# A change to a kernel

A Trainium2 kernel in Tile. Each change is traced through the code before it is run; then its result is given, and at the end why.

## The inputs

From the reference program:

~~~python
D_MODEL = 1024
BATCH = 1
SEQ = 256
DEPTH = 2
GRID_W = 64
CTX_LEN = 256
MIX_WIDTH = 2 * D_MODEL
SSD_WIDTH = D_MODEL
SSD_HEAD_DIM = 64
SSD_HEADS = SSD_WIDTH // SSD_HEAD_DIM
SSD_GROUPS = 2
SSD_HPG = SSD_HEADS // SSD_GROUPS
SSD_STATE = 128
SSD_CHUNK = 128
CONV_K = 3
CONV_CH = SSD_WIDTH + 2 * SSD_GROUPS * SSD_STATE
GLA_HEADS = 4
GLA_V_WIDTH = MIX_WIDTH - SSD_WIDTH
GLA_K_WIDTH = GLA_V_WIDTH // 2
GLA_DK = GLA_K_WIDTH // GLA_HEADS
GLA_DV = GLA_V_WIDTH // GLA_HEADS
GLA_GATE_RANK = 16
GLA_GATE_NORM = 16.0
GLA_CHUNK = 64
D_FF = 4 * D_MODEL
EPS = 1e-6
IN_COLS = (2 * SSD_WIDTH + 2 * SSD_GROUPS * SSD_STATE + 2 * SSD_HEADS
           + 2 * GLA_K_WIDTH + 2 * GLA_V_WIDTH + 2 * GLA_GATE_RANK)
kernel_name = 'hybrid_ssd_gla_prefix_dit_block'
_drawn_inputs = setup_inputs
def setup_inputs(seed: int = 0) -> dict:
    key = jax.random.key(seed)
    ks = jax.random.split(key, 24)
    D = D_MODEL
    f32 = jnp.float32
    def nrm(k, shape, scale):
        return jax.random.normal(k, shape, f32) * scale
    dt0 = jnp.exp(jax.random.uniform(ks[10], (DEPTH, 2, SSD_HEADS), f32)
                  * (math.log(0.1) - math.log(0.001)) + math.log(0.001))
    return {
        'x': nrm(ks[0], (BATCH, SEQ, D), 1.0),
        'c': nrm(ks[1], (BATCH, D), 1.0),
        'ctx': nrm(ks[2], (BATCH, CTX_LEN, D), 1.0),
        'c_ctx': nrm(ks[3], (D,), 1.0),
        'w_ada': nrm(ks[4], (DEPTH, D, 6 * D), 0.5 * D ** -0.5),
        'b_ada': nrm(ks[5], (DEPTH, 6 * D), 0.02),
        'norm1_g': 1.0 + nrm(ks[6], (DEPTH, D), 0.02),
        'w_in': nrm(ks[7], (DEPTH, D, IN_COLS), D ** -0.5),
        'conv_w': nrm(ks[8], (DEPTH, CONV_K, CONV_K, CONV_CH), 1.0 / CONV_K),
        'conv_b': nrm(ks[9], (DEPTH, CONV_CH), 0.02),
        'dt_bias': dt0 + jnp.log(-jnp.expm1(-dt0)),
        'a_log': jnp.log(jax.random.uniform(ks[11], (DEPTH, 2, SSD_HEADS), f32, minval=1.0, maxval=16.0)),
        'd_skip': 1.0 + nrm(ks[12], (DEPTH, 2, SSD_HEADS), 0.02),
        'ssd_norm_g': 1.0 + nrm(ks[13], (DEPTH, SSD_WIDTH), 0.02),
        'gla_w2': nrm(ks[14], (DEPTH, 2, GLA_GATE_RANK, GLA_K_WIDTH), GLA_GATE_RANK ** -0.5),
        'gla_b2': nrm(ks[15], (DEPTH, 2, GLA_K_WIDTH), 0.02),
        'gla_norm_g': 1.0 + nrm(ks[16], (DEPTH, GLA_DV), 0.02),
        'w_out': nrm(ks[17], (DEPTH, MIX_WIDTH, D), MIX_WIDTH ** -0.5),
        'norm2_g': 1.0 + nrm(ks[18], (DEPTH, D), 0.02),
        'w_ff1': nrm(ks[19], (DEPTH, D, D_FF), D ** -0.5),
        'w_ff2': nrm(ks[20], (DEPTH, D_FF, D), D_FF ** -0.5),
        'final_norm_g': 1.0 + nrm(ks[21], (D,), 0.02),
    }
def setup_inputs(seed=0):
    import zlib
    import numpy as np
    out = dict(_drawn_inputs(seed))
    spreads = {}
    factors = {'norm1_g': 4.978,
     'conv_b': 26.261,
     'd_skip': 200.0,
     'ssd_norm_g': 52.018,
     'gla_b2': 8.0,
     'gla_norm_g': 26.95,
     'norm2_g': 12.348,
     'final_norm_g': 20.732}
    for name, (base, spread) in spreads.items():
        noise = np.random.default_rng([zlib.crc32(name.encode()), seed]).standard_normal(out[name].shape)
        drawn = base * np.exp(spread * noise) if base else spread * noise
        out[name] = __import__('jax').numpy.asarray(drawn.astype(out[name].dtype))
    for name, factor in factors.items():
        out[name] = (out[name] * factor).astype(out[name].dtype)
    return out
~~~

## The kernel

This version passes the check below. Parts that the changes do not touch are left out, as marked.

~~~python
from contextlib import ExitStack
import concourse.bass as bass
import concourse.tile as tile
from concourse import mybir
from concourse.masks import make_identity
from concourse._compat import with_exitstack
F32 = mybir.dt.float32
BF16 = mybir.dt.bfloat16
F32R = mybir.dt.float32r
I32 = mybir.dt.int32
AF = mybir.ActivationFunctionType
ALU = mybir.AluOpType
PSUM = bass.MemoryType.PSUM
P = 128
D = 1024
KD = D // P
T = 512
EPS = 1e-6
C_Z, C_X, C_B, C_C, C_DT, C_Q, C_K, C_V, C_R, C_GA = (
    0, 1024, 2048, 2304, 2560, 2592, 3104, 3616, 4640, 5664)
@with_exitstack
def hybrid_kernel(ctx, tc, x, c, ctx_in, c_ctx, w_ada, b_ada, norm1_g, w_in, conv_w, conv_b,
# ... lines 23 to 25 left out
    V, S, G, PE = nc.vector, nc.scalar, nc.gpsimd, nc.tensor
    cp = ctx.enter_context(tc.tile_pool(name="cp", bufs=1))
    wp = ctx.enter_context(tc.tile_pool(name="wp", bufs=3))
    acc = ctx.enter_context(tc.tile_pool(name="acc", bufs=4, space=PSUM))
    spp = ctx.enter_context(tc.tile_pool(name="spp", bufs=4, space=PSUM))
    AHEAD = 700
    uid = [0]
    pool = [None]
    def nm(s):
        uid[0] += 1
        return f"{s}{uid[0]}"
    def spt():
        return spp.tile([P, 512], F32, tag="sp", name=nm("sp"))
    def act_(o, i, f, **kw):
        return S.activation(o, i, f, **kw)
    ident = cp.tile([P, P], F32, name="ident")
    make_identity(nc, ident)
    ones = cp.tile([P, 1], F32, name="ones")
    V.memset(ones, 1.0)
    mle_i = cp.tile([P, P], I32, name="mle_i")
    mge_i = cp.tile([P, P], I32, name="mge_i")
    mle = cp.tile([P, P], F32, name="mle")
    mge = cp.tile([P, P], F32, name="mge")
    for t_, sgn in ((mle_i, 1), (mle, 1), (mge_i, -1), (mge, -1)):
        G.memset(t_, 1)
        G.affine_select(t_, t_, pattern=[[sgn, P]], compare_op=ALU.is_ge, fill=0.0, base=0,
                        channel_multiplier=-sgn)
    m128 = cp.tile([P, 513], BF16, name="m128")
    m64 = cp.tile([P, 513], BF16, name="m64")
    for t_, s_ in ((m128, 128), (m64, 64)):
        V.memset(t_, 1.0)
        V.memset(t_[:, 0:513:s_], 0.0)
    sel = cp.tile([P, 48], F32R, name="sel")
    V.tensor_tensor(sel, ident[:, 0:48], ident[:, 64:112], op=ALU.add)
    comb = cp.tile([P, 2], F32, name="comb")
# ... lines 61 to 63 left out
    hT = cp.tile([P, KD, T], F32, name="hT")
    mods = [cp.tile([P, 48, 2], F32, name=f"mod{l}") for l in range(2)]
    gc1 = [cp.tile([P, KD, 2], F32, name=f"gc1_{l}") for l in range(2)]
    gc2 = [cp.tile([P, KD, 2], F32, name=f"gc2_{l}") for l in range(2)]
    cs = cp.tile([P, KD, 32], F32, name="cs")
    dtb = [cp.tile([48, 1], F32, name=f"dtb{l}") for l in range(2)]
    acol = [cp.tile([48, 1], F32, name=f"acol{l}") for l in range(2)]
    dsk = [cp.tile([P, 16], F32, name=f"dsk{l}") for l in range(2)]
    pA = cp.tile([P, P], F32, name="pA")
    pB = [cp.tile([P, 108], F32, name=f"pB{l}") for l in range(2)]
    pD = cp.tile([P, 84], F32, name="pD")
    with tc.tile_pool(name="st", bufs=1) as st:
        rD = st.tile([84, P], F32, name="rD")
# ... lines 77 to 85 left out
        for i in range(4):
            xt = st.tile([P, D], F32, name=f"xr{i}")
# ... lines 88 to 90 left out
        rA = st.tile([P, P], F32, name="rA")
# ... lines 92 to 94 left out
        rB = [st.tile([108, P], F32, name=f"rB{l}") for l in range(2)]
        for l in range(2):
            ld(rB[l], conv_w[l].rearrange("a b (f p) -> (a b f) p", p=P))
        dr = st.tile([P, 2, 2, 16], F32, name="dr")
        ld(dr, d_skip.unsqueeze(0).to_broadcast([P, 2, 2, 16]))
        for l in range(2):
# ... lines 101 to 107 left out
            V.tensor_scalar_mul(acol[l], acol[l], -1.0)
        def cols(dst, rows, n):
            ps = spt()
            PE.transpose(ps[:, 0:n], rows[0:n], ident[0:n, 0:n])
            V.tensor_copy(dst, ps[:, 0:n])
# ... lines 113 to 124 left out
    def bada(l, f):
        return pA[:, l * 48 + f:l * 48 + f + 1]
    cb_col = lambda l, f: pD[:, 16 + l * 12 + f:17 + l * 12 + f]
    sn_col = lambda l, f: pD[:, 40 + l * 8 + f:41 + l * 8 + f]
    b2_col = lambda l, d, h: pD[:, 56 + (l * 2 + d) * 4 + h:57 + (l * 2 + d) * 4 + h]
    fin_col = lambda f: pD[:, 72 + f:73 + f]
    gn_col = lambda l, f: pD[:, 80 + l * 2 + f:81 + l * 2 + f]
    cw_col = lambda l, ky, kx, f: pB[l][:, (ky * 3 + kx) * 12 + f:(ky * 3 + kx) * 12 + f + 1]
    def wraw(src, nk, ncol):
        raw = wp.tile([P, nk, ncol], F32, tag="wraw", name=nm("wr"))
        nc.sync.dma_start(raw, src.rearrange("(k p) c -> p k c", p=P))
        return raw
    def wsplit(raw, nk, ncol):
        hi = wp.tile([P, nk, ncol], F32R, tag="whi", name=nm("wh"))
        lo = wp.tile([P, nk, ncol], F32R, tag="wlo", name=nm("wl"))
        act_(hi, raw, AF.Copy)
        V.tensor_tensor(lo, raw, hi.bitcast(F32), op=ALU.subtract)
        return hi, lo
    def wblock(src, nk, ncol):
        with tc.high_priority(offset=AHEAD):
            return wsplit(wraw(src, nk, ncol), nk, ncol)
    def mm3(ps, a, b, start, stop):
        PE.matmul(ps, lhsT=a[0], rhs=b[0], start=start, stop=False)
        PE.matmul(ps, lhsT=a[0], rhs=b[1], start=False, stop=False)
        PE.matmul(ps, lhsT=a[1], rhs=b[0], start=False, stop=stop)
    def ada(l, blocks, rb=1):
        for b in blocks:
            ps = spt()
            for half in range(8 // rb):
                raw = pool[0].tile([P, rb, 512], F32, tag="t" if rb == 1 else "wada", name=nm("wa"))
                nc.sync.dma_start(raw, w_ada[l, half * rb * P:(half + 1) * rb * P, b * 512:b * 512 + 512]
                                  .rearrange("(k p) c -> p k c", p=P))
                for kk in range(rb):
                    k = half * rb + kk
                    j = k % 4
                    PE.matmul(ps[32 * j:32 * j + 32, :], lhsT=cs[:, k, :], rhs=raw[:, kk, :],
                              start=k < 4, stop=k >= 4, tile_position=(0, 32 * j))
            part = pool[0].tile([P, 512], F32, tag="t", name=nm("ada"))
            act_(part, ps, AF.Copy)
            p2 = spt()
            for i in range(4):
                PE.matmul(p2[:, 2 * i:2 * i + 2], lhsT=part[:, i * P:(i + 1) * P], rhs=comb,
                          start=True, stop=True)
            V.tensor_tensor(mods[l][:, b * 4:b * 4 + 4, :],
                            p2[:, 0:8].rearrange("p (a b) -> p a b", b=2),
                            pA[:, l * 48 + b * 4:l * 48 + b * 4 + 4].unsqueeze(2).to_broadcast([P, 4, 2]),
                            op=ALU.add)
    def gains(l, which):
        gc = (gc1, gc2)[which][l]
        s0 = 8 + 24 * which
        g0 = 96 + 16 * which + 8 * l
        V.scalar_tensor_tensor(gc, mods[l][:, s0:s0 + 8, :], 1.0,
                               pA[:, g0:g0 + 8].unsqueeze(2).to_broadcast([P, KD, 2]),
                               op0=ALU.add, op1=ALU.mult)
        return gc
    def rsqrt(src, n, mean, eps=EPS):
        v = cp.tile([P, n], F32, tag=f"rsv{n}", name=nm("rsv"), bufs=3)
        y = cp.tile([P, n], F32, tag=f"rsy{n}", name=nm("rsy"), bufs=3)
        t_ = cp.tile([P, n], F32, tag=f"rst{n}", name=nm("rst"), bufs=3)
        V.tensor_scalar(v, src, mean, eps, op0=ALU.mult, op1=ALU.add)
        act_(t_, v, AF.Ln)
        act_(y, t_, AF.Exp, scale=-0.5)
        V.tensor_tensor(t_, y, y, op=ALU.mult)
        V.tensor_tensor(t_, t_, v, op=ALU.mult)
        V.tensor_scalar(t_, t_, -0.5, 1.5, op0=ALU.mult, op1=ALU.add)
        V.tensor_tensor(y, y, t_, op=ALU.mult)
        return y
    def rms_stats(t0):
        n = (T - t0) // P
        ss = spt()
        for f in range(KD):
            sq = pool[0].tile([P, T], F32, tag="t", name=nm("sq"))
            act_(sq[:, t0:T], hT[:, f, t0:T], AF.Square)
            for i in range(n):
                PE.matmul(ss[:, i:i + 1], lhsT=sq[:, t0 + i * P:t0 + (i + 1) * P], rhs=ones,
                          start=f == 0 and i == 0, stop=f == KD - 1 and i == n - 1)
        return rsqrt(ss[:, 0:n], n, 1.0 / D)
    def segs(t0):
        return [(0, 256, 1), (256, 512, 0)] if t0 == 0 else [(256, 512, 0)]
    def norm_u(l, which, t0):
        y = rms_stats(t0)
        n = (T - t0) // P
        gc = gains(l, which)
        bc = spt()
        for i in range(n):
            PE.matmul(bc[:, t0 + i * P:t0 + (i + 1) * P], lhsT=y[:, i:i + 1].to_broadcast([P, P]),
                      rhs=ident, start=True, stop=True)
        u = []
        for f in range(KD):
            uh = pool[0].tile([P, T], F32R, tag="t", name=nm("uh"))
            ul = pool[0].tile([P, T], F32R, tag="t", name=nm("ul"))
            t_ = pool[0].tile([P, T], F32, tag="t", name=nm("nt"))
            V.tensor_tensor(t_[:, t0:T], hT[:, f, t0:T], bc[:, t0:T], op=ALU.mult)
            for a, b, v in segs(t0):
                V.tensor_scalar(t_[:, a:b], t_[:, a:b], gc[:, f, v:v + 1],
                                mods[l][:, 24 * which + f, v:v + 1], op0=ALU.mult, op1=ALU.add)
            act_(uh[:, t0:T], t_[:, t0:T], AF.Copy)
            V.tensor_tensor(ul[:, t0:T], t_[:, t0:T], uh[:, t0:T].bitcast(F32), op=ALU.subtract)
            u.append((uh, ul))
        return u
    def usl(u, k, a, b):
        return (u[k][0][:, a:b], u[k][1][:, a:b])
    def wsl(w, k, a, b):
        return (w[0][:, k, a:b], w[1][:, k, a:b])
    def proj_fm(w, u, c0, n, t0, evac, nk=KD):
        ncol = 256 if n % 256 == 0 else 128
        bk = 1024 // ncol
        for b in range(n // ncol):
            cc = c0 + b * ncol
            ws = [wblock(w[i * bk * P:(i + 1) * bk * P, cc:cc + ncol], bk, ncol) for i in range(nk // bk)]
            for f in range(ncol // P):
                ps = acc.tile([P, T], F32, tag="acc", name=nm("acc"))
                for k in range(nk):
                    mm3(ps[:, t0:T], wsl(ws[k // bk], k % bk, f * P, (f + 1) * P), usl(u, k, t0, T),
                        k == 0, k == nk - 1)
                with tc.high_priority(offset=AHEAD):
                    evac(b * (ncol // P) + f, ps)
    def proj_fk(w, u, c0, t0, evac, f0=0):
        pss = [acc.tile([P, T], F32, tag="acc", name=nm("acc")) for _ in range(4)]
        for b in range(4):
            wb = wblock(w[b * 2 * P:(b + 1) * 2 * P, c0:c0 + 512], 2, 512)
            for kk in range(2):
                k = b * 2 + kk
                for f in range(4):
                    mm3(pss[f][:, t0:T], wsl(wb, kk, f * P, (f + 1) * P), usl(u, k, t0, T), k == 0, k == KD - 1)
        for f in range(4):
            with tc.high_priority(offset=AHEAD):
                evac(f0 + f, pss[f])
    def proj_tm(w, u, c0, t0, evac):
        tl = list(range(t0 // P, 4))
        pss = {i: acc.tile([P, T], F32, tag="acc", name=nm("acc")) for i in tl}
        for b in range(4):
            wb = wblock(w[b * 2 * P:(b + 1) * 2 * P, c0:c0 + 512], 2, 512)
            for i in tl:
                for kk in range(2):
                    k = b * 2 + kk
                    mm3(pss[i], usl(u, k, i * P, (i + 1) * P), wsl(wb, kk, 0, 512), k == 0, k == KD - 1)
        for i in tl:
            with tc.high_priority(offset=AHEAD):
                evac(i, pss[i])
    def small(l, u):
        wv = w_in[l].rearrange("(k p) c -> p k c", p=P)
        w2 = mp.tile([112, 512], F32, tag="w2", name=nm("w2"), bufs=1)
        ps = acc.tile([P, T], F32, tag="acc", name=nm("acc"))
        for b in range(2):
            raw = wp.tile([P, 4, 112], F32, tag="wraw", name=nm("wr"))
# ... lines 271 to 281 left out
        ga = mp.tile([112, T], F32, tag="ga", name=nm("ga"), bufs=1)
        act_(ga[64:112], ps[64:112], AF.Copy)
        sA = mp.tile([112, T], F32, tag="t", name=nm("sA"))
        sB = mp.tile([112, T], F32, tag="t", name=nm("sB"))
        t1 = mp.tile([48, T], F32, tag="t", name=nm("t1"))
        t2 = mp.tile([48, T], F32, tag="t", name=nm("t2"))
        ahl = mp.tile([112, T], F32R, tag="ahl", name=nm("ahl"), bufs=1)
# ... lines 289 to 292 left out
        act_(t2, t2, AF.Exp, scale=-1.0)
        act_(t2, t2, AF.Ln, bias=1.0)
        V.scalar_tensor_tensor(t1, t1, 0.0, t2, op0=ALU.max, op1=ALU.add)
# ... lines 296 to 311 left out
        for s_ in (sA, sB):
# ... lines 313 to 315 left out
            tm = mp.tile([P, 4, 112], F32, tag=f"tm{len(tms)}", name=nm("tm"), bufs=1)
            act_(tm, pt[:, 0:448].rearrange("p (i r) -> p i r", r=112), AF.Copy)
            tms.append(tm)
        naf = mp.tile([P, 4, 16], F32, tag="naf", name=nm("naf"), bufs=1)
        V.tensor_scalar_mul(naf, tms[0][:, :, 0:16], -1.0)
        decs = []
        for d in range(2):
            pd = spt()
            row = P - 1 if d == 0 else 0
            for i in range(4):
                PE.matmul(pd[:, i * 16:i * 16 + 16], lhsT=ident[:, row:row + 1].to_broadcast([P, P]),
                          rhs=tms[1][:, i, 32 * d:32 * d + 16], start=True, stop=True)
            dec = mp.tile([P, 4, 16], F32, tag=f"dec{d}", name=nm("dec"), bufs=1)
            V.tensor_copy(dec, pd[:, 0:64].rearrange("p (i r) -> p i r", r=16))
            decs.append(dec)
        return dict(ga=ga, w2=w2, ahl=ahl, tm1=tms[0], naf=naf, tm2=tms[1], dec=decs)
    def mt(n="t"):
        return mp.tile([P, T], F32, tag="t", name=nm(n))
    def conv(l, f, ps, t0, dst):
        a = mt("cv")
        act_(a[:, t0:T], ps[:, t0:T], AF.Identity, bias=cb_col(l, f), scale=cw_col(l, 1, 1, f))
        if t0 == 0:
            for kx, o0, i0 in ((0, 1, 0), (2, 0, 1)):
                V.scalar_tensor_tensor(a[:, o0:o0 + 255], ps[:, i0:i0 + 255], cw_col(l, 1, kx, f),
                                       a[:, o0:o0 + 255], op0=ALU.mult, op1=ALU.add)
        a3 = a[:, 256:512].rearrange("p (y x) -> p y x", x=64)
        p3 = ps[:, 256:512].rearrange("p (y x) -> p y x", x=64)
        for ky in range(3):
            for kx in range(3):
                if ky == 1 and kx == 1:
                    continue
                y0, y1 = max(0, 1 - ky), min(4, 5 - ky)
                x0, x1 = max(0, 1 - kx), min(64, 65 - kx)
                V.scalar_tensor_tensor(a3[:, y0:y1, x0:x1],
                                       p3[:, y0 + ky - 1:y1 + ky - 1, x0 + kx - 1:x1 + kx - 1],
                                       cw_col(l, ky, kx, f), a3[:, y0:y1, x0:x1],
                                       op0=ALU.mult, op1=ALU.add)
        act_(dst[:, t0:T], a[:, t0:T], AF.Silu)
    def bcast(ap, n):
        return ap.unsqueeze(2).to_broadcast([ap.shape[0], ap.shape[1], n])
    def to_tok(src, dst):
        ps = spt()
        for i in range(4):
            PE.transpose(ps[:, i * P:(i + 1) * P], src[:, i * P:(i + 1) * P], ident)
        act_(dst, ps.rearrange("p (i c) -> p i c", c=P), AF.Copy)
    def to_heads(slabs, tl, gcol):
        t0 = tl[0] * P
        ps = spt()
        for i in tl:
            PE.transpose(ps[:, i * P:(i + 1) * P], slabs(i), ident)
        hh = mp.tile([P, T], F32R, tag="t", name=nm("hh"))
        hl = mp.tile([P, T], F32R, tag="t", name=nm("hl"))
        act_(hh[:, t0:T], ps[:, t0:T], AF.Copy, scale=gcol)
        V.scalar_tensor_tensor(hl[:, t0:T], ps[:, t0:T], gcol, hh[:, t0:T].bitcast(F32),
                               op0=ALU.mult, op1=ALU.subtract)
        return hh, hl
    def ssd_in(l, g, u, t0, after=None):
        r = {}
        xt = mp.tile([P, 4, 512], F32, tag="A", bufs=NA, name=nm("xt"))
        r["x"] = xt
        def evX(f, ps):
            sx = mt("sx")
            conv(l, g * 4 + f, ps, 0, sx)
            to_tok(sx, xt[:, :, f * P:(f + 1) * P])
        if after is not None:
            proj_fk(w_in[l], u, C_X + g * 512, 0, evX)
            r["sm"] = after()
        else:
            proj_fm(w_in[l], u, C_X + g * 512, 512, 0, evX)
        r["B"] = mt("BT")
        r["C"] = mt("CT")
        bt = mt("Bt").rearrange("p (i c) -> p i c", c=P)
        r["Bt"] = bt
        def evB(f, ps):
            conv(l, 8 + g, ps, 0, r["B"])
            to_tok(r["B"], bt)
        proj_fm(w_in[l], u, C_B + g * P, P, 0, evB)
        proj_fm(w_in[l], u, C_C + g * P, P, t0, lambda f, ps: conv(l, 10 + g, ps, t0, r["C"]))
        zt = mp.tile([P, 4, 512], F32, tag="A", bufs=NA, name=nm("zt"))
        r["z"] = zt
        proj_tm(w_in[l], u, C_Z + g * 512, t0, lambda i, ps: act_(zt[:, i, :], ps, AF.Silu))
        return r
    def ssd_scan(l, g, r, sm, t0):
        tl = list(range(t0 // P, 4))
        n = len(tl)
        BT, CT, Bt, xt, zt = r["B"], r["C"], r["Bt"], r["x"], r["z"]
        tm1, tm2, dec, ahl, naf = sm["tm1"], sm["tm2"], sm["dec"], sm["ahl"], sm["naf"]
        x4 = xt.rearrange("p i (h q) -> p i h q", q=64)
        y = mp.tile([P, 4, 512], F32, tag="A", bufs=NA, name=nm("y"))
        H = {}
        for d, order in ((0, (0, 1, 2, 3)), (1, (1, 0, 3, 2))):
            prev = None
            hst = mp.tile([P, 3, 512], F32, tag="A", bufs=NA, name=nm("H"))
            for idx, i in enumerate(order):
                H[d, i] = prev
                if idx == 3:
                    break
                xw = mt("xw")
                V.tensor_tensor(xw.rearrange("p (h q) -> p h q", q=64), x4[:, i],
                                bcast(tm2[:, i, 64 + 32 * d + 8 * g:72 + 32 * d + 8 * g], 64), op=ALU.mult)
                ps = spt()
                PE.matmul(ps, lhsT=Bt[:, i, :], rhs=xw, start=True, stop=True)
                nh = hst[:, idx]
                if prev is None:
                    act_(nh, ps, AF.Copy)
                else:
                    V.tensor_tensor(nh.rearrange("p (h q) -> p h q", q=64),
                                    prev.rearrange("p (h q) -> p h q", q=64),
# ... lines 424 to 429 left out
        for i in tl:
            for d in range(2):
                if H[d, i] is None:
                    continue
                ps = spt()
                PE.matmul(ps, lhsT=CT[:, i * P:(i + 1) * P], rhs=H[d, i], start=True, stop=True)
                e = bcast(tm2[:, i, 32 * d + 8 * g:32 * d + 8 * g + 8], 64)
                t_ = mt("yo")
                V.tensor_tensor(t_.rearrange("p (h q) -> p h q", q=64),
                                ps.rearrange("p (h q) -> p h q", q=64), e, op=ALU.mult)
                V.tensor_tensor(y[:, i], y[:, i], t_, op=ALU.add)
        pc = spt()
        for i in tl:
            PE.matmul(pc[:, i * P:(i + 1) * P], lhsT=BT[:, i * P:(i + 1) * P], rhs=CT[:, i * P:(i + 1) * P],
                      start=True, stop=True)
        cbf, cbb = mt("cbf"), mt("cbb")
        def v3(t_):
            return t_[:, t0:T].rearrange("p (i t) -> p i t", t=P)
        for dst, m in ((cbf, mle), (cbb, mge)):
            V.tensor_tensor(v3(dst), v3(pc), m.unsqueeze(1).to_broadcast([P, n, P]), op=ALU.mult)
        for hp in range(4):
            py = spt()
            for hh in range(2):
                hg = g * 8 + hp * 2 + hh
                gm = mt("gm")
                w = mt("w")
                for d in range(2):
                    pa = spt()
                    rr = 32 * d + hg
                    PE.matmul(pa[:, t0:T], lhsT=sel[0:112, rr:rr + 1].to_broadcast([112, P]),
                              rhs=ahl[:, t0:T], start=True, stop=True)
                    if d == 0:
                        for i in tl:
                            sl = slice(i * P, (i + 1) * P)
                            act_(gm[:, sl], pa[:, sl], AF.Identity, bias=naf[:, i, hg:hg + 1])
                    else:
                        for i in tl:
                            sl = slice(i * P, (i + 1) * P)
                            V.scalar_tensor_tensor(gm[:, sl], pa[:, sl], tm1[:, i, rr:rr + 1], gm[:, sl],
                                                   op0=ALU.subtract, op1=ALU.min)
                act_(gm[:, t0:T], gm[:, t0:T], AF.Exp)
                for i in tl:
                    sl = slice(i * P, (i + 1) * P)
                    act_(w[:, sl], cbf[:, sl], AF.Copy, scale=tm1[:, i, 64 + hg:65 + hg])
                    V.scalar_tensor_tensor(w[:, sl], cbb[:, sl], tm1[:, i, 96 + hg:97 + hg], w[:, sl],
                                           op0=ALU.mult, op1=ALU.add)
                V.tensor_tensor(w[:, t0:T], w[:, t0:T], gm[:, t0:T], op=ALU.mult)
                for i in tl:
                    PE.matmul(py[:, i * P + hh * 64:i * P + hh * 64 + 64], lhsT=w[:, i * P:(i + 1) * P],
# ... lines 479 to 481 left out
        ss = cp.tile([P, 4], F32, tag="ss", name=nm("ss"), bufs=2)
        for i in tl:
            V.tensor_tensor(y[:, i], y[:, i], zt[:, i], op=ALU.mult)
            act_(mt("sq"), y[:, i], AF.Square, accum_out=ss[:, i:i + 1])
        rs = rsqrt(ss[:, tl[0]:4], n, 1.0 / 512)
        for i in tl:
            V.tensor_scalar(y[:, i], y[:, i], rs[:, i - tl[0]:i - tl[0] + 1], None, op0=ALU.mult)
        return [to_heads(lambda i: y[:, i, f * P:(f + 1) * P], tl, sn_col(l, g * 4 + f)) for f in range(4)]
    def gla_in(l, p, u, t0):
        r = {"q": [], "k": []}
        def ev(key, t0_):
            def f_(f, ps):
                t_ = mt(key)
                act_(t_[:, t0_:T], ps[:, t0_:T], AF.Copy)
                r[key].append(t_)
            return f_
        proj_fm(w_in[l], u, C_K + p * 256, 256, 0, ev("k", 0))
        proj_fm(w_in[l], u, C_Q + p * 256, 256, t0, ev("q", t0))
        vt = mp.tile([P, 4, 512], F32, tag="A", bufs=NA, name=nm("vt"))
        rt = mp.tile([P, 4, 512], F32, tag="A", bufs=NA, name=nm("rt"))
        proj_tm(w_in[l], u, C_V + p * 512, 0, lambda i, ps: act_(vt[:, i, :], ps, AF.Copy))
        proj_tm(w_in[l], u, C_R + p * 512, t0, lambda i, ps: act_(rt[:, i, :], ps, AF.Silu))
        r["v"], r["r"] = vt, rt
        return r
    def gla_head(l, h, r, sm, t0):
        hh = h % 2
# ... lines 508 to 510 left out
        q, k, vt, rt = r["q"][hh], r["k"][hh], r["v"], r["r"]
        vsl = lambda i: vt[:, i, hh * 256:hh * 256 + 256]
        ql, kl, dc = [], [], []
        def v4(t_):
            return t_.rearrange("p (i s t) -> p i s t", s=2, t=64)
        for d in range(2):
            pg = spt()
            PE.matmul(pg, lhsT=sm["w2"][64 + 32 * d:80 + 32 * d, h * P:(h + 1) * P],
                      rhs=sm["ga"][64 + 32 * d:80 + 32 * d, :], start=True, stop=True)
            t1, t2 = mt("g1"), mt("g2")
            b2 = b2_col(l, d, h)
            V.tensor_scalar(t1, pg, b2, 0.0, op0=ALU.add, op1=ALU.min)
            act_(t2, pg, AF.Abs, bias=b2)
            act_(t2, t2, AF.Exp, scale=-1.0)
            act_(t2, t2, AF.Ln, bias=1.0)
            V.tensor_tensor(t1, t1, t2, op=ALU.subtract)
            if d == 0:
                V.tensor_tensor_scan(t2, m64[:, 0:T], t1, 0.0, op0=ALU.mult, op1=ALU.add)
            else:
                V.tensor_tensor_scan(t2[:, ::-1], m64[:, 1:T + 1][:, ::-1], t1[:, ::-1], 0.0,
                                     op0=ALU.mult, op1=ALU.add)
            act_(t1, t2, AF.Exp, scale=1.0 / 16)
            act_(t2, t2, AF.Exp, scale=-1.0 / 16)
            dd = mp.tile([P, 4, 2], F32, tag="dd", name=nm("dd"), bufs=4)
            e4 = v4(t1)
            V.tensor_copy(dd, e4[:, :, :, 63 if d == 0 else 0])
            qk = mp.tile([P, 2, 4, 3, 64], F32, tag="A", bufs=NA, name=nm("qk"))
            qq, kk = qk[:, 0], qk[:, 1]
            for s in range(2):
                V.scalar_tensor_tensor(qq[:, i0:4, 2 * s, :], v4(q)[:, i0:4, s], float(P) ** -0.5,
                                       e4[:, i0:4, s], op0=ALU.mult, op1=ALU.mult)
            V.tensor_tensor(kk[:, :, 0:3:2, :], v4(k), v4(t2), op=ALU.mult)
            first, second = (0, 1) if d == 0 else (1, 0)
            V.tensor_tensor(qq[:, i0:4, 1, :], qq[:, i0:4, 2 * second, :],
                            bcast(dd[:, i0:4, first], 64), op=ALU.mult)
# ... lines 546 to 550 left out
        sst = mp.tile([P, 2, 3, 256], F32, tag="A", bufs=NA, name=nm("St"))
        for d, order in ((0, (0, 1, 2, 3)), (1, (1, 0, 3, 2))):
            ko = 64 if d == 0 else 0
            pk = spt()
            km = mt("km")
            o3 = order[:3]
            for i in o3:
                PE.transpose(pk[:, i * P:(i + 1) * P], kl[d][:, i, ko:ko + P], ident)
            lo_, hi_ = min(o3) * P, (max(o3) + 1) * P
            if d == 0:
                act_(km[:, lo_:hi_], pk[:, lo_:hi_], AF.Copy)
            else:
                act_(km[:, 0:256], pk[:, 0:256], AF.Copy)
                act_(km[:, 384:512], pk[:, 384:512], AF.Copy)
            prev = None
            first, second = (0, 1) if d == 0 else (1, 0)
            for idx, i in enumerate(order):
                St[d, i] = prev
                if idx == 3:
                    break
                ps = spt()
                PE.matmul(ps[:, 0:256], lhsT=km[:, i * P:(i + 1) * P], rhs=vsl(i), start=True, stop=True)
                ns = sst[:, d, idx]
                d1 = dc[d][:, i, first:first + 1]
                d2 = dc[d][:, i, second:second + 1]
                if prev is None:
                    act_(ns, ps[:, 0:256], AF.Copy, scale=d2)
                else:
                    V.scalar_tensor_tensor(ns, prev, d1, ps[:, 0:256], op0=ALU.mult, op1=ALU.add)
                    V.tensor_scalar(ns, ns, d2, None, op0=ALU.mult)
                prev = ns
        att = []
        for d in range(2):
            pa = spt()
            for i in tl:
                for s in range(2):
                    PE.matmul(pa[64 * s:64 * s + 64, i * P:(i + 1) * P], lhsT=kl[d][:, i, 128 * s:128 * s + 64],
                              rhs=ql[d][:, i, 64 * s:64 * s + P], start=True, stop=True,
                              tile_position=(0, 64 * s))
            at = mt("at")
            G.memset(at, 0.0)
            m = mle_i if d == 0 else mge_i
            V.copy_predicated(at[:, t0:T].rearrange("p (i t) -> p i t", t=P),
                              m.unsqueeze(1).to_broadcast([P, n, P]),
                              pa[:, t0:T].rearrange("p (i t) -> p i t", t=P))
            att.append(at)
        V.tensor_tensor(att[0][:, t0:T], att[0][:, t0:T], att[1][:, t0:T], op=ALU.add)
        ss = cp.tile([P, 4], F32, tag="ss", name=nm("ss"), bufs=2)
        pos = {}
        for i in tl:
            if i % 2 == 0:
                po = spt()
            p_ = po[:, (i % 2) * 256:(i % 2) * 256 + 256]
            pos[i] = p_
            ops = [(att[0][:, i * P:(i + 1) * P], vsl(i))]
            for d in range(2):
                if St[d, i] is not None:
                    ops.append((ql[d][:, i, 64 * d:64 * d + P], St[d, i]))
            for j, (a, b) in enumerate(ops):
                PE.matmul(p_, lhsT=a, rhs=b, start=j == 0, stop=j == len(ops) - 1)
            act_(mt("sq")[:, 0:256], p_, AF.Square, accum_out=ss[:, i:i + 1])
        rs = rsqrt(ss[:, i0:4], n, 1.0 / 256)
        ozs = {}
        for i in tl:
            if i % 2 == 0:
                ozs[i] = mp.tile([P, 2, 256], F32, tag="t", name=nm("oz"))
                ozs[i + 1] = ozs[i]
            V.scalar_tensor_tensor(ozs[i][:, i % 2], pos[i], rs[:, i - i0:i - i0 + 1], rt[:, i, hh * 256:hh * 256 + 256],
                                   op0=ALU.mult, op1=ALU.mult)
        return [to_heads(lambda i: ozs[i][:, i % 2, f * P:(f + 1) * P], tl, gn_col(l, f)) for f in range(2)]
    def add_res(l, which, t0):
        def ev(f, ps):
            for a, b, v in segs(t0):
                V.scalar_tensor_tensor(hT[:, f, a:b], ps[:, a:b], mods[l][:, 16 + 24 * which + f, v:v + 1],
                                       hT[:, f, a:b], op0=ALU.mult, op1=ALU.add)
        return ev
    def out_part(l, row0, hd, t0):
        proj_fm(w_out[l, row0:row0 + 512], hd, 0, D, t0, add_res(l, 0, t0), nk=4)
    def ff(l, u, t0, hook):
        for qt in range(4):
            hid = []
            def ev(f, ps):
                hh = fp.tile([P, T], F32R, tag="t", name=nm("fh"))
                hl = fp.tile([P, T], F32R, tag="t", name=nm("fl"))
                t_ = fp.tile([P, T], F32, tag="t", name=nm("ft"))
                act_(t_[:, t0:T], ps[:, t0:T], AF.Relu)
                act_(hh[:, t0:T], t_[:, t0:T], AF.Square)
                V.tensor_tensor(t_[:, t0:T], t_[:, t0:T], t_[:, t0:T], op=ALU.mult)
                V.tensor_tensor(hl[:, t0:T], t_[:, t0:T], hh[:, t0:T].bitcast(F32), op=ALU.subtract)
                hid.append((hh, hl))
            if qt == 0:
                proj_fk(w_ff1[l], u, 0, t0, ev)
                proj_fm(w_ff1[l], u, 512, 512, t0, ev)
            else:
                proj_fm(w_ff1[l], u, qt * 1024, 1024, t0, ev)
            hook(qt)
            proj_fm(w_ff2[l, qt * 1024:(qt + 1) * 1024], hid, 0, D, t0, add_res(l, 1, t0))
    NA, NT = 7, 39
    with tc.tile_pool(name="sa", bufs=6, reuse_waits="tile") as sa:
        pool[0] = sa
        ada(0, range(0, 4), 4)
    for l in range(2):
        t0 = 0 if l == 0 else 256
        with tc.tile_pool(name=f"mp{l}", bufs=NT, reuse_waits="tile") as mp:
            pool[0] = mp
            u = norm_u(l, 0, 0)
            s0 = ssd_in(l, 0, u, t0, lambda: small(l, u))
            sm = s0["sm"]
            if l == 0:
                ada(0, (4, 5))
            hs0 = ssd_scan(l, 0, s0, sm, t0)
            s1 = ssd_in(l, 1, u, t0)
            out_part(l, 0, hs0, t0)
            hs1 = ssd_scan(l, 1, s1, sm, t0)
            g0 = gla_in(l, 0, u, t0)
            if l == 0:
                ada(0, range(6, 9))
            hg0 = gla_head(l, 0, g0, sm, t0) + gla_head(l, 1, g0, sm, t0)
            g1 = gla_in(l, 1, u, t0)
            if l == 0:
                ada(0, range(9, 12))
            hg1 = gla_head(l, 2, g1, sm, t0) + gla_head(l, 3, g1, sm, t0)
            out_part(l, 512, hs1, t0)
            out_part(l, 1024, hg0, t0)
            out_part(l, 1536, hg1, t0)
        with tc.tile_pool(name=f"fp{l}", bufs=54, reuse_waits="tile") as fp:
            pool[0] = fp
            u = norm_u(l, 1, t0)
            ff(l, u, t0, (lambda qt: ada(1, range(qt * 3, qt * 3 + 3))) if l == 0 else (lambda qt: None))
    with tc.tile_pool(name="op", bufs=4, reuse_waits="tile") as op:
        pool[0] = op
        pts = []
        for i in range(2):
            for b in range(2):
                pts.append((i, b, acc.tile([P, T], F32, tag="acc", name=nm("acc"))))
        for f in range(KD):
            V.tensor_scalar(hT[:, f, 0:256], hT[:, f, 256:T], fin_col(f), None, op0=ALU.mult)
            for i, b, ps in pts:
                if f // 4 == b:
                    PE.transpose(ps[:, f % 4 * P:f % 4 * P + P], hT[:, f, i * P:(i + 1) * P], ident)
        y = rms_stats(256)
        for i, b, ps in pts:
            ot = op.tile([P, 512], F32, tag="ot", name=nm("ot"))
# ... lines 694 to 698 left out
_INS = ['x', 'c', 'ctx', 'c_ctx', 'w_ada', 'b_ada', 'norm1_g', 'w_in', 'conv_w', 'conv_b', 'dt_bias', 'a_log',
        'd_skip', 'ssd_norm_g', 'gla_w2', 'gla_b2', 'gla_norm_g', 'w_out', 'norm2_g', 'w_ff1', 'w_ff2',
        'final_norm_g']
_OUTS = [((1, 256, 1024), 'float32')]
def kernel(**inputs):
# ... lines 704 to 710 left out
    for name in _INS:
        a = _np.ascontiguousarray(inputs[name])
        arrays[f"in_{name}_dram"] = a
        args.append(nc.dram_tensor(f"in_{name}_dram", a.shape, _mybir.dt.from_np(a.dtype), kind="ExternalInput").ap())
    for i, (shape, dtype) in enumerate(_OUTS):
        dt = _mybir.dt.from_np(_np.dtype(dtype))
        args.append(nc.dram_tensor(f"out_{i}_dram", shape, dt, kind="ExternalOutput").ap())
# ... lines 718 to 723 left out
~~~

## The check

Each version is built for the chip and then run in the instruction-level simulator with its race detector on. The run must end, and the outputs must be finite and agree with the reference within bounds. A version can fail by a data race, a semaphore race, a deadlock, NaN or inf, wrong values, a read of memory that it has not written, or a refusal by the build. The simulator fills memory that was never written with NaN and refuses most reads of bytes that still belong to an earlier tile. Tile gives a tile its slot at its first write; tiles of one tag take their slots in the order in which the code first writes them, while other ready work may be reordered; a deadlock over slots is found when the kernel is built.

## Change 1, to the kernel above

~~~diff
--- before.py
+++ after.py
@@ -140,26 +140,34 @@
         act_(hi, raw, AF.Copy)
         V.tensor_tensor(lo, raw, hi.bitcast(F32), op=ALU.subtract)
         return hi, lo
+    fill = []
+    nblk = [0]
     def wblock(src, nk, ncol):
+        nblk[0] += 1
+        if fill and nblk[0] % 4 == 0:
+            ada(*fill.pop(0))
         with tc.high_priority(offset=AHEAD):
             return wsplit(wraw(src, nk, ncol), nk, ncol)
     def mm3(ps, a, b, start, stop):
         PE.matmul(ps, lhsT=a[0], rhs=b[0], start=start, stop=False)
         PE.matmul(ps, lhsT=a[0], rhs=b[1], start=False, stop=False)
         PE.matmul(ps, lhsT=a[1], rhs=b[0], start=False, stop=stop)
-    def ada(l, blocks, rb=1):
+    def ada(l, blocks, rb=2):
         for b in blocks:
             ps = spt()
             for half in range(8 // rb):
-                raw = pool[0].tile([P, rb, 512], F32, tag="t" if rb == 1 else "wada", name=nm("wa"))
-                nc.sync.dma_start(raw, w_ada[l, half * rb * P:(half + 1) * rb * P, b * 512:b * 512 + 512]
-                                  .rearrange("(k p) c -> p k c", p=P))
+                src = w_ada[l, half * rb * P:(half + 1) * rb * P, b * 512:b * 512 + 512]
+                if rb == 2:
+                    raw = wraw(src, rb, 512)
+                else:
+                    raw = pool[0].tile([P, rb, 512], F32, tag="wada", name=nm("wa"))
+                    nc.sync.dma_start(raw, src.rearrange("(k p) c -> p k c", p=P))
                 for kk in range(rb):
                     k = half * rb + kk
                     j = k % 4
                     PE.matmul(ps[32 * j:32 * j + 32, :], lhsT=cs[:, k, :], rhs=raw[:, kk, :],
                               start=k < 4, stop=k >= 4, tile_position=(0, 32 * j))
-            part = pool[0].tile([P, 512], F32, tag="t", name=nm("ada"))
+            part = cp.tile([P, 512], F32, tag="part", name=nm("ada"))
             act_(part, ps, AF.Copy)
             p2 = spt()
             for i in range(4):
@@ -331,8 +339,12 @@
         return dict(ga=ga, w2=w2, ahl=ahl, tm1=tms[0], naf=naf, tm2=tms[1], dec=decs)
     def mt(n="t"):
         return mp.tile([P, T], F32, tag="t", name=nm(n))
+    def bt_(n="b"):
+        return mp.tile([P, T], F32, tag="bc", bufs=7, name=nm(n))
+    def sc(n="s"):
+        return mp.tile([P, T], F32, tag="s", bufs=NS, name=nm(n))
     def conv(l, f, ps, t0, dst):
-        a = mt("cv")
+        a = mp.tile([P, T], F32, tag="cv", bufs=NC, name=nm("cv"))
         act_(a[:, t0:T], ps[:, t0:T], AF.Identity, bias=cb_col(l, f), scale=cw_col(l, 1, 1, f))
         if t0 == 0:
             for kx, o0, i0 in ((0, 1, 0), (2, 0, 1)):
@@ -350,7 +362,9 @@
                                        p3[:, y0 + ky - 1:y1 + ky - 1, x0 + kx - 1:x1 + kx - 1],
                                        cw_col(l, ky, kx, f), a3[:, y0:y1, x0:x1],
                                        op0=ALU.mult, op1=ALU.add)
+        dst = a if dst is None else dst
         act_(dst[:, t0:T], a[:, t0:T], AF.Silu)
+        return dst
     def bcast(ap, n):
         return ap.unsqueeze(2).to_broadcast([ap.shape[0], ap.shape[1], n])
     def to_tok(src, dst):
@@ -374,17 +388,16 @@
         xt = mp.tile([P, 4, 512], F32, tag="A", bufs=NA, name=nm("xt"))
         r["x"] = xt
         def evX(f, ps):
-            sx = mt("sx")
-            conv(l, g * 4 + f, ps, 0, sx)
+            sx = conv(l, g * 4 + f, ps, 0, None)
             to_tok(sx, xt[:, :, f * P:(f + 1) * P])
         if after is not None:
             proj_fk(w_in[l], u, C_X + g * 512, 0, evX)
             r["sm"] = after()
         else:
             proj_fm(w_in[l], u, C_X + g * 512, 512, 0, evX)
-        r["B"] = mt("BT")
-        r["C"] = mt("CT")
-        bt = mt("Bt").rearrange("p (i c) -> p i c", c=P)
+        r["B"] = bt_("BT")
+        r["C"] = bt_("CT")
+        bt = bt_("Bt").rearrange("p (i c) -> p i c", c=P)
         r["Bt"] = bt
         def evB(f, ps):
             conv(l, 8 + g, ps, 0, r["B"])
@@ -410,7 +423,7 @@
                 H[d, i] = prev
                 if idx == 3:
                     break
-                xw = mt("xw")
+                xw = sc("xw")
                 V.tensor_tensor(xw.rearrange("p (h q) -> p h q", q=64), x4[:, i],
                                 bcast(tm2[:, i, 64 + 32 * d + 8 * g:72 + 32 * d + 8 * g], 64), op=ALU.mult)
                 ps = spt()
@@ -434,7 +447,7 @@
                 ps = spt()
                 PE.matmul(ps, lhsT=CT[:, i * P:(i + 1) * P], rhs=H[d, i], start=True, stop=True)
                 e = bcast(tm2[:, i, 32 * d + 8 * g:32 * d + 8 * g + 8], 64)
-                t_ = mt("yo")
+                t_ = sc("yo")
                 V.tensor_tensor(t_.rearrange("p (h q) -> p h q", q=64),
                                 ps.rearrange("p (h q) -> p h q", q=64), e, op=ALU.mult)
                 V.tensor_tensor(y[:, i], y[:, i], t_, op=ALU.add)
@@ -442,7 +455,7 @@
         for i in tl:
             PE.matmul(pc[:, i * P:(i + 1) * P], lhsT=BT[:, i * P:(i + 1) * P], rhs=CT[:, i * P:(i + 1) * P],
                       start=True, stop=True)
-        cbf, cbb = mt("cbf"), mt("cbb")
+        cbf, cbb = sc("cbf"), sc("cbb")
         def v3(t_):
             return t_[:, t0:T].rearrange("p (i t) -> p i t", t=P)
         for dst, m in ((cbf, mle), (cbb, mge)):
@@ -451,8 +464,8 @@
             py = spt()
             for hh in range(2):
                 hg = g * 8 + hp * 2 + hh
-                gm = mt("gm")
-                w = mt("w")
+                gm = sc("gm")
+                w = sc("w")
                 for d in range(2):
                     pa = spt()
                     rr = 32 * d + hg
@@ -482,7 +495,7 @@
         ss = cp.tile([P, 4], F32, tag="ss", name=nm("ss"), bufs=2)
         for i in tl:
             V.tensor_tensor(y[:, i], y[:, i], zt[:, i], op=ALU.mult)
-            act_(mt("sq"), y[:, i], AF.Square, accum_out=ss[:, i:i + 1])
+            act_(sc("sq"), y[:, i], AF.Square, accum_out=ss[:, i:i + 1])
         rs = rsqrt(ss[:, tl[0]:4], n, 1.0 / 512)
         for i in tl:
             V.tensor_scalar(y[:, i], y[:, i], rs[:, i - tl[0]:i - tl[0] + 1], None, op0=ALU.mult)
@@ -491,7 +504,7 @@
         r = {"q": [], "k": []}
         def ev(key, t0_):
             def f_(f, ps):
-                t_ = mt(key)
+                t_ = bt_(key)
                 act_(t_[:, t0_:T], ps[:, t0_:T], AF.Copy)
                 r[key].append(t_)
             return f_
@@ -517,7 +530,7 @@
             pg = spt()
             PE.matmul(pg, lhsT=sm["w2"][64 + 32 * d:80 + 32 * d, h * P:(h + 1) * P],
                       rhs=sm["ga"][64 + 32 * d:80 + 32 * d, :], start=True, stop=True)
-            t1, t2 = mt("g1"), mt("g2")
+            t1, t2 = sc("g1"), sc("g2")
             b2 = b2_col(l, d, h)
             V.tensor_scalar(t1, pg, b2, 0.0, op0=ALU.add, op1=ALU.min)
             act_(t2, pg, AF.Abs, bias=b2)
@@ -552,7 +565,7 @@
         for d, order in ((0, (0, 1, 2, 3)), (1, (1, 0, 3, 2))):
             ko = 64 if d == 0 else 0
             pk = spt()
-            km = mt("km")
+            km = sc("km")
             o3 = order[:3]
             for i in o3:
                 PE.transpose(pk[:, i * P:(i + 1) * P], kl[d][:, i, ko:ko + P], ident)
@@ -587,7 +600,7 @@
                     PE.matmul(pa[64 * s:64 * s + 64, i * P:(i + 1) * P], lhsT=kl[d][:, i, 128 * s:128 * s + 64],
                               rhs=ql[d][:, i, 64 * s:64 * s + P], start=True, stop=True,
                               tile_position=(0, 64 * s))
-            at = mt("at")
+            at = sc("at")
             G.memset(at, 0.0)
             m = mle_i if d == 0 else mge_i
             V.copy_predicated(at[:, t0:T].rearrange("p (i t) -> p i t", t=P),
@@ -596,7 +609,7 @@
             att.append(at)
         V.tensor_tensor(att[0][:, t0:T], att[0][:, t0:T], att[1][:, t0:T], op=ALU.add)
         ss = cp.tile([P, 4], F32, tag="ss", name=nm("ss"), bufs=2)
-        pos = {}
+        pos, ozs = {}, {}
         for i in tl:
             if i % 2 == 0:
                 po = spt()
@@ -608,13 +621,12 @@
                     ops.append((ql[d][:, i, 64 * d:64 * d + P], St[d, i]))
             for j, (a, b) in enumerate(ops):
                 PE.matmul(p_, lhsT=a, rhs=b, start=j == 0, stop=j == len(ops) - 1)
-            act_(mt("sq")[:, 0:256], p_, AF.Square, accum_out=ss[:, i:i + 1])
+            if i % 2 == 0:
+                oz = sc("oz").rearrange("p (i c) -> p i c", c=256)
+            ozs[i] = oz
+            act_(oz[:, i % 2], p_, AF.Square, accum_out=ss[:, i:i + 1])
         rs = rsqrt(ss[:, i0:4], n, 1.0 / 256)
-        ozs = {}
         for i in tl:
-            if i % 2 == 0:
-                ozs[i] = mp.tile([P, 2, 256], F32, tag="t", name=nm("oz"))
-                ozs[i + 1] = ozs[i]
             V.scalar_tensor_tensor(ozs[i][:, i % 2], pos[i], rs[:, i - i0:i - i0 + 1], rt[:, i, hh * 256:hh * 256 + 256],
                                    op0=ALU.mult, op1=ALU.mult)
         return [to_heads(lambda i: ozs[i][:, i % 2, f * P:(f + 1) * P], tl, gn_col(l, f)) for f in range(2)]
@@ -626,7 +638,7 @@
         return ev
     def out_part(l, row0, hd, t0):
         proj_fm(w_out[l, row0:row0 + 512], hd, 0, D, t0, add_res(l, 0, t0), nk=4)
-    def ff(l, u, t0, hook):
+    def ff(l, u, t0):
         for qt in range(4):
             hid = []
             def ev(f, ps):
@@ -643,9 +655,8 @@
                 proj_fm(w_ff1[l], u, 512, 512, t0, ev)
             else:
                 proj_fm(w_ff1[l], u, qt * 1024, 1024, t0, ev)
-            hook(qt)
             proj_fm(w_ff2[l, qt * 1024:(qt + 1) * 1024], hid, 0, D, t0, add_res(l, 1, t0))
-    NA, NT = 7, 39
+    NA, NT, NS, NC = 6, 25, 8, 3
     with tc.tile_pool(name="sa", bufs=6, reuse_waits="tile") as sa:
         pool[0] = sa
         ada(0, range(0, 4), 4)
@@ -653,30 +664,32 @@
         t0 = 0 if l == 0 else 256
         with tc.tile_pool(name=f"mp{l}", bufs=NT, reuse_waits="tile") as mp:
             pool[0] = mp
+            if l == 0:
+                fill += [(0, (b,)) for b in range(4, 12)]
             u = norm_u(l, 0, 0)
             s0 = ssd_in(l, 0, u, t0, lambda: small(l, u))
             sm = s0["sm"]
-            if l == 0:
-                ada(0, (4, 5))
             hs0 = ssd_scan(l, 0, s0, sm, t0)
             s1 = ssd_in(l, 1, u, t0)
+            hs1 = ssd_scan(l, 1, s1, sm, t0)
             out_part(l, 0, hs0, t0)
-            hs1 = ssd_scan(l, 1, s1, sm, t0)
             g0 = gla_in(l, 0, u, t0)
-            if l == 0:
-                ada(0, range(6, 9))
             hg0 = gla_head(l, 0, g0, sm, t0) + gla_head(l, 1, g0, sm, t0)
             g1 = gla_in(l, 1, u, t0)
-            if l == 0:
-                ada(0, range(9, 12))
             hg1 = gla_head(l, 2, g1, sm, t0) + gla_head(l, 3, g1, sm, t0)
             out_part(l, 512, hs1, t0)
             out_part(l, 1024, hg0, t0)
             out_part(l, 1536, hg1, t0)
-        with tc.tile_pool(name=f"fp{l}", bufs=54, reuse_waits="tile") as fp:
+            while fill:
+                ada(*fill.pop(0))
+        with tc.tile_pool(name=f"fp{l}", bufs=56, reuse_waits="tile") as fp:
             pool[0] = fp
+            if l == 0:
+                fill += [(1, (b,)) for b in range(12)]
             u = norm_u(l, 1, t0)
-            ff(l, u, t0, (lambda qt: ada(1, range(qt * 3, qt * 3 + 3))) if l == 0 else (lambda qt: None))
+            ff(l, u, t0)
+            while fill:
+                ada(*fill.pop(0))
     with tc.tile_pool(name="op", bufs=4, reuse_waits="tile") as op:
         pool[0] = op
         pts = []
~~~

### Trace

1. Hunks, in order.
- `wblock` gains `nblk` and `fill`: every fourth call runs one `ada` block.
- `ada` defaults to `rb=2`, loads through `wraw` (tag "wraw", 3 slots), and puts `part` in `cp` with one slot.
- `bt_` adds tag "bc" (7 slots), `sc` adds tag "s" (8), and `conv` uses tag "cv" (3) and may write in place.
- `ssd_in`, `ssd_scan`, `gla_in` and `gla_head` move temporaries from "t" to those tags. `oz` now also takes the Square output.
- `ff` loses `hook`. `NA` goes 7 to 6, `NT` 39 to 25, and `fp` takes 56 slots.
- The driver moves `out_part(l, 0, hs0, t0)` behind the second `ssd_scan`, and the explicit `ada` calls become `fill`.

2. Do the `fill` blocks write `mods` before it is read? In layer 0, `proj_fk` makes calls 1 to 4, and call 4 pops block 4. B and C are calls 5 and 6, and z is 7 to 10, so call 8 pops block 5. The second `ssd_in` makes calls 11 to 20 and pops 6, 7 and 8. `out_part(0)` reads `mods` columns 16 to 23, which are blocks 4 and 5, already traced. `norm_u(l, 1, …)` follows `while fill:`, which drains the rest. Layer 1 has the same drain after `ff`. These reads have their writers. Lines 271 to 281 of `small` are left out, so the counts could shift there.

3. `ada` operands. `wraw(src, 2, 512)` has four kilobytes per partition, the same as the `[P, 8, 128]` and `[P, 4, 256]` blocks. k runs 0 to 7 over four halves; `start=k < 4` opens each column group at k = 0 to 3 and closes it at k = 4 to 7. The four groups lie on four 32-partition quadrants, and the Trainium skill's PSUM page makes the cleared region bank by quadrant, so one group's start spares the others. `part` with one slot is freed by its four matmuls. Nothing is wrong in the arithmetic.

4. In-place Silu and `oz`. `dst = a if dst is None else dst` then `act_(dst[:, t0:T], a[:, t0:T], AF.Silu)` reads and writes the same elements. For `oz`, the Square result is overwritten whole by `V.scalar_tensor_tensor(ozs[i][:, i % 2], pos[i], …)`, which reads PSUM, not the square. Layer 1 has tiles 2 and 3 only, and i = 2 allocates. Values survive.

5. Space in bytes per partition, from printed tiles. `cp` about 28,064 with `part`; `wp` 9 x 4096 = 36,864; two-kilobyte tags 25 + 7 + 8 + 3 = 43, so 88,064; "A" 6 x 8192 = 49,152; `w2`, `ga`, `ahl`, `tm`, `naf`, `dec`, `dd` 10,624. The sum is 212,768 against about 208 KiB. By the printed lines it fits, tightly; left-out allocations are not guessed. `fp` at 56 x 2048 = 114,688 is smaller than `mp`.

6. Are 25 slots of "t" enough? `norm_u` leaves 8 pairs `uh`, `ul`: 16 tiles, live until the last projection of the second `gla_in`. `small` adds `sA`, `sB`, `t1`, `t2`, making 20, later freed. The first `ssd_scan` ends in four `to_heads`, each writing `hh` and `hl`: 8 tiles, total 24. Before the change `out_part(l, 0, hs0, t0)` stood ahead of the second scan, and 39 slots held 16 + 8 + 8 = 32 anyway. Now the second scan's four `to_heads` come with `hs0` still unread. `hh` of f = 0 takes slot 25; `hl` of f = 0 has none. It waits for an `hs0` tile or a `u` tile.

7. Can `out_part(0)` run early and release `hs0`? Tile may reorder ready work, and its matmuls need only `hs0`, weights and "acc" banks, so the late place alone does not prove a cycle. `proj_fm(..., nk=4)` with n = 1024 makes 4 blocks of 256 columns, and each block's matmuls read all four `hs0` pairs (`usl(u, k, t0, T)`, k = 0 to 3). So no `hs0` tile is freed before the last of the four blocks has been multiplied, which needs its weights.

8. What stands before those weights? The four `wblock` calls are 21 to 24, and one of any four consecutive calls is a multiple of 4. With `fill` still holding blocks 9, 10 and 11, it runs `ada(*fill.pop(0))`, at call 24 for block 9. That `ada` calls `wraw` four times before the block's own `wraw`. "wraw" has 3 slots, and first writes go in code order, so the block's raw tile cannot be written until the `ada` raw tiles have been consumed by matmuls into `ps = spt()`.

9. Can that `ps` have a bank? "sp" has 4 slots. Ahead of it in code order come the `ps` tiles of `to_heads` f = 0, 1, 2, 3. The f = 0 bank is still read by the `hl` write of step 6, so it is held; f = 1 to 3 wait behind it for their own `hh` and `hl`, which come later in "t" order. Four banks, four holders: the `ada` tile is fifth.

10. The cycle: `hl` of f = 0 waits for `hs0`; `hs0` waits for the last block's weights; these wait for "wraw" slots; those wait for the `ada` matmuls; these wait for an "sp" bank; the bank waits for `hl`. `u` cannot break it, since `gla_in`'s weight blocks come after `out_part`'s in "wraw" order. A shift of the count in `small` only moves the `ada` to another of the four calls, still at or before the last block.

11. Later places. With `u` 16 and `hs1` 8 live, the eight `hg0` tiles also meet one free slot, and `gla_in` again pops `ada`. This is the same kind of pressure, reached only after step 10. The "bc" count (3 + 3 tiles, then 4 + 4 in 7 slots) frees in order as `gla_head` consumes `q` and `k`.

12. Weighing. Values, bank groups and initial writes close on the printed lines. Space is tight, a lesser chance of refusal. The slot cycle holds on every order the tag rule allows, in layer 0. The forecast is a deadlock, found when the kernel is built.

Verdict before the run: it deadlocks (chance of passing: 7 in 100).

### Result

The version deadlocked.

~~~text
DeadlockException: Deadlock detected!
Tile wr431_2409 (needed by I-2410, InstDMACopy from kernel.py::135) is waiting for a slot of tag 'wraw' of pool 'wp' (bufs=3); all of that tag's slots are held by wr428_2397, wr429_2401, wr430_2405.
Tile hl402_2258 (needed by I-2260, InstTensorScalarPtr from kernel.py::383) is waiting for a slot of tag 't' of pool 'mp0' (bufs=25); all of that tag's slots are held by hh238_1376, hh241_1385, hh244_1394, hh247_1403, hh401_2257, hl239_1377, hl242_1386, hl245_1395, hl248_1404, uh46_383, uh49_391, uh52_399, uh55_407, uh58_415, uh61_423, uh64_431, uh67_439, ul47_384, ul50_392, ul53_400, ul56_408, ul59_416, ul62_424, ul65_432, ul68_440.
Tile sp427_2396 (needed by I-2399, InstMatmult from kernel.py::168) is waiting for a slot of tag 'sp' of pool 'spp' (bufs=4); all of that tag's slots are held by sp400_2252, sp403_2261, sp406_2270, sp409_2279.
If the tiles on a line above must be live at the same time, raise bufs= for their tag or give some of them another tag.
  line 731, in kernel: with _tile.TileContext(nc) as tc:
~~~

## Trying a fix

Steps 6 to 10 found this cycle: `hl402` lacks a "t" slot, `sp400` to `sp409` are the four `to_heads` banks, and `sp427` is the `ada` bank. `wr431` is that `ada`'s own fourth raw tile. `hs0`, and `hs1` at step 11's peak, can be consumed earlier.

~~~diff
--- before.py
+++ after.py
@@ -672,11 +672,11 @@
             hs0 = ssd_scan(l, 0, s0, sm, t0)
             s1 = ssd_in(l, 1, u, t0)
+            out_part(l, 0, hs0, t0)
             hs1 = ssd_scan(l, 1, s1, sm, t0)
-            out_part(l, 0, hs0, t0)
             g0 = gla_in(l, 0, u, t0)
+            out_part(l, 512, hs1, t0)
             hg0 = gla_head(l, 0, g0, sm, t0) + gla_head(l, 1, g0, sm, t0)
             g1 = gla_in(l, 1, u, t0)
             hg1 = gla_head(l, 2, g1, sm, t0) + gla_head(l, 3, g1, sm, t0)
-            out_part(l, 512, hs1, t0)
             out_part(l, 1024, hg0, t0)
             out_part(l, 1536, hg1, t0)
~~~

In code order "t" now peaks at 24 of 25: `u` 16 with `hs0`, then `hs1`, then `hg0`, and later `hg0` with `hg1` makes 16. Each `out_part`, with any `ada` inside it, precedes the `to_heads` that need its slots. Blocks 4 and 5 are still traced before column 16 is read. No tile size changes; the tight space total of step 5 and left-out allocations remain the main risk. Chance of passing: 88 in 100.

The patched version passed the check.

The run confirms the order: with both `out_part` calls earlier, the version builds and its outputs agree, though it was not run on a chip. It is a cure: the `hs0` call returns to its earlier place, and the rest of the change stays, `fill` and the smaller tags included. What is given up is the later place of that call. The patch also moves the `hs1` call, which the change had left in place. No run tested the earlier `hs0` call without this second move, so the need for the `hs1` move is not proven.

## Why change 1 failed

The deciding rule is Tile's, as stated in the check: tiles of one tag are first written in code order. Work that must free a slot may therefore not depend on a later tile of another full tag whose holders are released only after that slot is free. Before the change, `NT` = 39 held `u`, `hs0` and `hs1` together, 32 tiles, and `out_part(l, 0, hs0, t0)` came ahead of the second scan.

On a chip. The build stops while the instructions are being ordered, so no program exists and nothing reaches a chip.

The trace in hindsight. The forecast was right: steps 6 to 10 closed the cycle that the build reported, and the count in step 8 holds.

Step 11 is loose in "`gla_in` again pops `ada`": blocks 10 and 11 go at calls 28 and 32, inside the `gla_in` of `g0`, before `hg0`. When the `gla_in` of `g1` runs, `fill` is empty. The pressure on "t" in that step stands by count.

Step 5 counted printed tiles only, so left-out allocations stayed open. The patched version changes no tile size and passes, which settles the space doubt.

To carry over. When filler work is put inside a shared weight loader and tag sizes are cut, list the holders, at the filler's call, of each tag from which the filler needs a slot. Check that the release of the slot it needs does not wait, directly or through other tags, on a load queued behind the filler.
